# A change to a kernel

A Trainium2 kernel in Tile. Each change is traced through the code before it is run; then its result is given, and at the end why.

## The inputs

From the reference program:

~~~python
D_MODEL = 1024
BATCH = 1
SEQ = 1024
DEPTH = 2
N_A_LAYERS = DEPTH // 2
N_B_LAYERS = DEPTH - N_A_LAYERS
HG_HEADS = 8
HG_DIM = D_MODEL // HG_HEADS
HG_CHUNK = 32
SW_Q_HEADS = 16
SW_KV_HEADS = 4
SW_HEAD_DIM = D_MODEL // SW_Q_HEADS
SW_GROUP = SW_Q_HEADS // SW_KV_HEADS
SW_WINDOW = 128
REL_BUCKETS = 32
REL_MAX_DIST = 128
FFN_DIM = 2816
CONV_WIDTH = 3
ALPHA = (2.0 * DEPTH) ** 0.25
BETA = (8.0 * DEPTH) ** -0.25
LN_EPS = 1e-5
RMS_EPS = 1e-6
kernel_name = "yoco_hgrn2_swa_sink_convffn"
_drawn_inputs = setup_inputs
def setup_inputs(seed: int = 0) -> dict:
    key = jax.random.key(seed)
    ks = jax.random.split(key, 24)
    D, F = D_MODEL, FFN_DIM
    kv_dim = SW_KV_HEADS * SW_HEAD_DIM
    nrm = jax.random.normal
    x = nrm(ks[0], (BATCH, SEQ, D), jnp.float32)
    hgrn_w_in = nrm(ks[1], (N_A_LAYERS, D, 4 * D), jnp.float32) * D ** -0.5
    hgrn_w_in = hgrn_w_in.at[..., 2 * D:3 * D].multiply(BETA)
    hgrn_lb_logits = nrm(ks[2], (N_A_LAYERS + 1, D), jnp.float32) * 0.5
    hgrn_gnorm_w = 1.0 + 0.02 * nrm(ks[3], (N_A_LAYERS, HG_DIM), jnp.float32)
    hgrn_w_out = nrm(ks[4], (N_A_LAYERS, D, D), jnp.float32) * D ** -0.5 * BETA
    swa_w_q = nrm(ks[5], (N_B_LAYERS, D, D), jnp.float32) * D ** -0.5
    swa_sinks = nrm(ks[6], (N_B_LAYERS, SW_Q_HEADS), jnp.float32) * 0.5
    swa_w_out = nrm(ks[7], (N_B_LAYERS, D, D), jnp.float32) * D ** -0.5 * BETA
    shared_w_kv = nrm(ks[8], (D, 2 * kv_dim), jnp.float32) * D ** -0.5
    shared_w_kv = shared_w_kv.at[:, kv_dim:].multiply(BETA)
    rel_bias = nrm(ks[9], (REL_BUCKETS, SW_Q_HEADS), jnp.float32) * 0.5
    ffn_w_in = nrm(ks[10], (DEPTH, D, 2 * F), jnp.float32) * D ** -0.5 * BETA
    ffn_conv_w = nrm(ks[11], (DEPTH, CONV_WIDTH, 2 * F), jnp.float32) * CONV_WIDTH ** -0.5
    ffn_conv_b = nrm(ks[12], (DEPTH, 2 * F), jnp.float32) * 0.02
    ffn_w_out = nrm(ks[13], (DEPTH, F, D), jnp.float32) * F ** -0.5 * BETA
    ln_mix_g = 1.0 + 0.02 * nrm(ks[14], (DEPTH, D), jnp.float32)
    ln_mix_b = 0.02 * nrm(ks[15], (DEPTH, D), jnp.float32)
    ln_ffn_g = 1.0 + 0.02 * nrm(ks[16], (DEPTH, D), jnp.float32)
    ln_ffn_b = 0.02 * nrm(ks[17], (DEPTH, D), jnp.float32)
    return {"x": x, "hgrn_w_in": hgrn_w_in, "hgrn_lb_logits": hgrn_lb_logits,
            "hgrn_gnorm_w": hgrn_gnorm_w, "hgrn_w_out": hgrn_w_out,
            "swa_w_q": swa_w_q, "swa_sinks": swa_sinks, "swa_w_out": swa_w_out,
            "shared_w_kv": shared_w_kv, "rel_bias": rel_bias,
            "ffn_w_in": ffn_w_in, "ffn_conv_w": ffn_conv_w, "ffn_conv_b": ffn_conv_b,
            "ffn_w_out": ffn_w_out, "ln_mix_g": ln_mix_g, "ln_mix_b": ln_mix_b,
            "ln_ffn_g": ln_ffn_g, "ln_ffn_b": ln_ffn_b}
def setup_inputs(seed=0):
    import zlib
    import numpy as np
    out = dict(_drawn_inputs(seed))
    spreads = {}
    factors = {'hgrn_lb_logits': 4.483,
     'hgrn_gnorm_w': 25.717,
     'swa_sinks': 37.944,
     'rel_bias': 4.733,
     'ffn_conv_b': 8.0}
    for name, (base, spread) in spreads.items():
        noise = np.random.default_rng([zlib.crc32(name.encode()), seed]).standard_normal(out[name].shape)
        drawn = base * np.exp(spread * noise) if base else spread * noise
        out[name] = __import__('jax').numpy.asarray(drawn.astype(out[name].dtype))
    for name, factor in factors.items():
        out[name] = (out[name] * factor).astype(out[name].dtype)
    return out
~~~

## The kernel

This version passes the check below. Parts that the changes do not touch are left out, as marked.

~~~python
from contextlib import ExitStack, nullcontext
import numpy as np
import concourse.bass as bass
import concourse.tile as tile
from concourse import mybir
from concourse._compat import with_exitstack
from concourse.masks import make_identity
F32 = mybir.dt.float32
F32R = mybir.dt.float32r
U8 = mybir.dt.uint8
AF = mybir.ActivationFunctionType
ALU = mybir.AluOpType
P = 128
S = 1024
D = 1024
NB = S // P
KC = D // P
BL = 32
NH = 8
FF = 2816
NF = FF // P
ALPHA = float(4.0 ** 0.25)
# ... lines 23 to 43 left out
class Order:
    def __init__(self):
        self.t = 0.0
        self.chains = []
    def spawn(self, gen, delay=0.0):
        task = [self.t + delay, gen]
        self.chains.append(task)
        return task
    def step(self, task):
        try:
            wait = next(task[1])
            task[0] = self.t + wait
        except StopIteration:
            task[1] = None
            self.chains.remove(task)
    def tick(self):
        for task in sorted(self.chains, key=lambda k: k[0]):
# ... lines 61 to 63 left out
        for task in tasks:
# ... lines 65 to 67 left out
def trunk(ctx: ExitStack, tc: tile.TileContext, a: dict, out: bass.AP):
    nc = tc.nc
    PS = bass.MemoryType.PSUM
    od = Order()
    EN = mybir.EngineType
    cp = ctx.enter_context(tc.tile_pool(name="cp", bufs=1))
    sm = ctx.enter_context(tc.tile_pool(name="sm", bufs=2))
# ... lines 75 to 77 left out
    drp = ctx.enter_context(tc.tile_pool(name="drp", bufs=1, space=bass.MemoryType.DRAM))
    cp.tile([P, 224], F32, name="pad0")
    T = cp.tile([P, 2, KC, S], F32R, name="T")
    HL = cp.tile([P, 12 * 1024], F32R, name="HL")
    ident = cp.tile([P, P], F32, name="ident")
    nhalf = cp.tile([P, 1], F32, name="nhalf")
    par = cp.tile([P, 81], F32, name="par")
    cwt = cp.tile([P, 2, 4, 2 * NF], F32, name="cwt")
    lbt = cp.tile([P, 2, NH], F32, name="lbt")
    msk = cp.tile([P, 7 * BL + P], U8, name="msk")
    cp.tile([P, 120], F32, name="pad1")
    h2d = drp.tile([P, 8, D], F32, name="h2d")
    ynd = drp.tile([P, 8, D], F32, name="ynd")
    gd = drp.tile([P, NF, S], F32, name="gd")
    rbd = drp.tile([16, 2 * P], F32, name="rbd")
    lmd = drp.tile([2, 2, D], F32, name="lmd")
    bsd = [drp.tile([P, FF // 256, 2, D], F32, name=f"bsd{l}") for l in range(2)]
    def psmm():
        return mmp.tile([P, 512], F32, name="psmm")
    def psax():
        return axp.tile([P, 1024], F32, name="psax")
    def urgent():
        return tc.high_priority(offset=300)
# ... lines 101 to 110 left out
        for view, src in loads(raw):
# ... lines 112 to 119 left out
    def split_into(hl, raw, eng=None):
# ... lines 121 to 128 left out
    def col_unit(w, c0, eng=None):
        wv = w.rearrange("(kc p) c -> p kc c", p=P)
        hl = unit(lambda r: [(r.rearrange("p (k c) -> p k c", k=KC), wv[:, :, c0:c0 + P])], eng)
        return hl.rearrange("p h (k c) -> p h k c", k=KC)
    def mm3(ps, st, mv, start, stop, n=512, group=True):
        free = dict(skip_group_check=not group)
        nc.tensor.matmul(ps, st(0), mv(0), start=start, stop=False, **free)
# ... lines 136 to 141 stand in the diff
    def tr(ps, src):
        nc.tensor.transpose(ps, src, ident)
        od.t += 0.109
    def proj_T(hl, half, ps):
# ... lines 146 to 155 left out
    def split(hi, lo, src, eng=None):
        nc.scalar.copy(hi, src)
        return low_part(lo, src, hi, eng)
    def split_scaled(hi, lo, src, scale):
        nc.scalar.activation(hi, src, AF.Copy, scale=scale)
        nc.vector.scalar_tensor_tensor(lo, src, scale, hi.bitcast(F32), op0=ALU.mult, op1=ALU.subtract)
    half_stats = {}
    def ln_half(tb, i):
        if tb not in half_stats:
            half_stats[tb] = sm.tile([P, 2, 6], F32, name="st", bufs=8)
        nc.vector.bn_stats(half_stats[tb][:, i, :], Y[:, tb, i * 512:(i + 1) * 512])
    def ln_stats(tb):
        st = half_stats.pop(tb)
        mv = sm.tile([P, 2], F32, name="mv")
# ... lines 170 to 176 left out
        ps = psax()
        for kc in range(KC):
            tr(ps[:, kc * P:(kc + 1) * P], Y[:, tb, kc * P:(kc + 1) * P])
        ts = slice(tb * P, (tb + 1) * P)
        split(T[:, 0, :, ts], T[:, 1, :, ts], ps.rearrange("p (k t) -> p k t", k=KC))
    def ln_by_rows(tb, rows, dst, n=1):
        y = Y[:, tb, :]
        mv, rs = ln_stats(tb)
        parts = [slice(h * D // n, (h + 1) * D // n) for h in range(n)]
        for hs in parts:
            nc.vector.scalar_tensor_tensor(y[:, hs], y[:, hs], mv[:, 0:1], rows[0][:, hs],
                                           op0=ALU.subtract, op1=ALU.mult)
        for hs in parts:
# ... lines 190 to 197 left out
        ts = slice(t0 * P, t1 * P)
# ... lines 199 to 202 left out
    def out_unit(rows, u, eng=None):
        hl = unit(out_loads(rows, 0, (2 * u, 2 * u + 1)), eng)
# ... lines 205 to 208 left out
        first = ring["raw"]
# ... lines 210 to 216 left out
    def out_part(ps, us, tb, kcs, first=0, last=KC - 1):
        for kc in kcs:
            mm3(ps, lambda j: T[:, j, kc, tb * P:(tb + 1) * P], lambda j: us[kc][:, j, :], kc == first, kc == last)
            od.tick()
    def out_proj(us, begun, raws, rows, resid, ff, ln):
        tasks, late = [], []
        for tb in range(NB):
            nc.sync.dma_start(Y[:, tb, :], resid(tb))
        ff.row_loads()
        for tb, ps in enumerate(begun):
# ... lines 227 to 252 left out
    sub, add = ALU.subtract, ALU.add
    tt = nc.vector.tensor_tensor
# ... lines 255 to 257 left out
    class Up:
        def __init__(self, l, pool, rx):
            self.l, self.rx = l, rx
            self.wv = a["ffn_w_in"][l].rearrange("(kc p) c -> p kc c", p=P)
            first = pool.tile([P, 2, 2, 4, 512], F32R, name="TX")
            self.pair = first
            self.TX = [first[:, 0], first[:, 1], pool.tile([P, 2, 4, 512], F32R, name="TZ")]
            self.W, self.raw, self.pieces, self.turned = {}, {}, 0, set()
            self.lows, self.ahead, self.sums = [], None, list(range(FF // 128))
# ... lines 267 to 338 left out
        def weight_steps(self, fc):
            blocks, r1, r2 = self.raw.pop(fc)
            b11, b21, b12, b22 = r1[:, 0], r1[:, 1], r2[:, 0], r2[:, 1]
# ... lines 342 to 345 left out
            tt(b12, b22, b12, op=sub)
            tt(b22, b22, b11, op=sub)
            tt(b21, b21, b22, op=sub)
            yield
# ... lines 350 to 374 stand in the diff
                      3: lambda j, k: TX[1][:, j, k, :], 4: lambda j, k: T[:, j, 4 + k, 512:],
                      5: lambda j, k: T[:, j, k, 512:], 6: lambda j, k: TX[0][:, j, k, :],
# ... lines 377 to 385 left out
        def chained(self, p, fc, banks):
            A, B, M = [banks.get(i) for i in (1, 2, 5)]
            C = Y[:, 2 * (fc % 2):2 * (fc % 2) + 2, :]
            C11, C21, C12, C22 = C[:, 0, :512], C[:, 0, 512:], C[:, 1, :512], C[:, 1, 512:]
            self.product(p, fc, {2: B, 5: M, 3: M}.get(p, A), first=p in (1, 2, 5), group=p == 2)
            ahead, lows = self.ahead, self.lows
            if p == 3:
                tt(C12, C12, M, op=add)
                self.second = self.convolve(3, fc, C)
                if fc + 2 < NF:
                    self.ahead = ahead = self.weight_steps(fc + 2)
# ... lines 397 to 425 stand in the diff
            elif p == 1:
                nc.scalar.copy(C11, A)
                next(self.silu)
                next(self.silu, None)
        def begun(self, p, fc, ps, banks):
            C = Y[:, 2 * (fc % 2):2 * (fc % 2) + 2, :]
            C11, C21, C12, C22 = C[:, 0, :512], C[:, 0, 512:], C[:, 1, :512], C[:, 1, 512:]
# ... lines 433 to 443 left out
        def collect(self, p, fc, ps):
            C = Y[:, 2 * (fc % 2):2 * (fc % 2) + 2, :]
# ... lines 446 to 461 left out
        def convolve(self, p, fc, C):
# ... lines 463 to 468 left out
            for sh in (1, 2):
                nc.vector.scalar_tensor_tensor(c[:, sh:], u[:, :S - sh], cwt[:, l, 2 - sh, ci:ci + 1],
                                               c[:, sh:], op0=ALU.mult, op1=ALU.add)
            yield
            if part == 0:
# ... lines 474 to 480 stand in the diff
            ax = [tiles[i % 2][:, i // 2 * 512:(i // 2 + 1) * 512] for i in range(4)]
            for (p, fc), ps in zip([(p, fc) for p in (4, 5) for fc in range(2)], ax):
# ... lines 483 to 506 left out
            for p, fc in todo:
# ... lines 508 to 516 left out
                elif fc == 2 or fc == 3 and p == 1:
                    own = held[fc].get({6: 1, 7: 1, 4: 1, 3: 5}.get(p, p))
                    self.product(p, fc, own, first=p in (1, 2, 5), group=p == 2)
                    self.begun(p, fc, own, held[fc])
                    if p == 3:
# ... lines 522 to 528 stand in the diff
                if fc == NF - 1 and p in (5, 2, 4):
                    down.ahead.append(down.operands(0, len(down.ahead)))
            for _ in self.second:
                pass
    class Down:
        H = NF // 2
        ORDER = [1, 2, 5, 6, 7, 3, 4]
        def __init__(self, l, raw):
# ... lines 537 to 543 stand in the diff
            self.raw = self.raw[:3 - n] + [pool.tile([P, 1024], F32, name="rd")] + self.raw[3 - n:]
        def block_a(self, dst, k, ar, ac):
            nc.sync.dma_start(dst, gd[:, ac * self.H + k, ar * 512:(ar + 1) * 512])
# ... lines 547 to 552 left out
        def operands(self, i, k):
# ... lines 554 to 592 left out
            else:
                hl = T[:, (j - 7) // 4, (j - 7) % 4 * 2:(j - 7) % 4 * 2 + 2, :]
            hl = hl.rearrange("p h (b n) -> p h b n", b=2)
            split(hl[:, 0], hl[:, 1], x)
            return hl
# ... lines 598 to 610 stand in the diff
                task = ln(tb if p == 3 else tb + 4, self)
# ... lines 612 to 651 stand in the diff
    x = a["x"][0]
# ... lines 653 to 658 stand in the diff
                                    w_iv[:, 4 * u:4 * u + 4, 2 * D + h * P:2 * D + (h + 2) * P])])
        def one_load(h, g):
# ... lines 661 to 667 stand in the diff
            ps = psmm()
            proj_tok(us, tp, ps)
            return nc.scalar.copy(VT[0][:, :, 2 * tp:2 * tp + 2].rearrange("p e t c -> p t e c"),
# ... lines 671 to 673 left out
        one = hp.tile([P, P], F32, name="one")
        nc.gpsimd.memset(one, 1.0)
        A = hp.tile([P, NB, P], F32, name="A")
        nc.gpsimd.memset(A, 0.0)
        Ab = hp.tile([P, NB, BL], F32, name="Ab")
        nc.gpsimd.memset(Ab, 0.0)
# ... lines 680 to 686 stand in the diff
            def x_load(tb):
                nc.sync.dma_start(X[:, tb, :], x[tb * P:(tb + 1) * P, :])
            def x_block(tb):
                ps = psax()
                for kc in range(KC):
                    tr(ps[:, kc * P:(kc + 1) * P], X[:, tb, kc * P:(kc + 1) * P])
# ... lines 693 to 699 stand in the diff
            def x_pair(tb):
# ... lines 701 to 705 left out
            mf = hp.tile([P, 7 * BL + P], F32, name="fg")
            with tc.manual_schedule(engines={EN.PE, EN.SP, EN.Activation, EN.DVE}):
# ... lines 708 to 726 left out
                us = [hl.rearrange("p h (k c) -> p h k c", k=4)]
                x_block(0)
# ... lines 729 to 734 stand in the diff
                for tb in range(4, 6):
                    x_load(tb)
                rawf = one_load(0, 1)
                for tb in range(6, NB):
# ... lines 739 to 767 left out
        def conv_params():
            yield 290.0
            crs = []
            for l in range(2):
                for k in range(2):
                    cr = hp.tile([88, P], F32, name="cr", bufs=4)
                    for j in range(2):
                        q = 2 * k + j
                        src = a["ffn_conv_w"][l, q] if q < 3 else a["ffn_conv_b"][l]
                        nc.sync.dma_start(cr[44 * j:44 * (j + 1), :], src.rearrange("(c p) -> c p", p=P))
                    crs.append((l, k, cr))
            rb = hp.tile([32, 16], F32, name="rb")
            nc.sync.dma_start(rb, a["rel_bias"])
# ... lines 781 to 795 stand in the diff
        pools = {3: ExitStack(), 6: ExitStack()}
        SX = {}
        for p in (3, 6):
            SX[p] = pools[p].enter_context(tc.tile_pool(name=f"sx{p}", bufs=1, side="right", reuse_waits="tile")).tile(
                [P, 2, 4, 512], F32R, name=f"sx{p}")
        SX[7] = HL[:, :4096].rearrange("p (h k n) -> p h k n", h=2, k=4)
        blocks = lambda t: t.rearrange("p (k t) -> p k t", k=KC)
        for tb in range(4):
# ... lines 804 to 811 stand in the diff
            split(SX[3][:, 0, :, ts], SX[3][:, 1, :, ts], a12)
            split(SX[7][:, 0, :, ts], SX[7][:, 1, :, ts], a21)
        ring8 = HL[:, 4096:].rearrange("p (s h n) -> p s h n", s=8, h=2)
        pairs = [("fq", 1), ("g", 1), ("fq", 2), ("v", 2), ("fq", 3), ("g", 3), ("fq", 4), ("v", 4), ("fq", 5),
# ... lines 816 to 894 left out
        bank = {}
# ... lines 896 to 899 left out
        dest = {}
        H0, H1 = slice(0, 512), slice(512, 1024)
        def product(n, p):
            kind, h = pairs[n]
            if p == 1:
                bank[n] = {1: psmm()}
                if kind == "fq":
# ... lines 907 to 913 stand in the diff
                    dest[n] = [VT[h // 2][:, i].rearrange("p a b -> p (a b)") for i in range(2)]
            if p in (2, 5):
                bank[n][p] = psmm()
# ... lines 917 to 927 left out
            M = bank[n].get(5)
# ... lines 929 to 947 left out
                        state["kp"] = hp.tile([P, S], F32, name="kp")
# ... lines 949 to 958 left out
            if p == (3 if n < N - 1 else 4):
                if kind == "fq":
                    weights["out"][h] = D1, D0, state["kp"]
                    state["projected"] = h
                    if state["done"] == h - 1:
                        od.step(chain)
                elif kind == "v":
# ... lines 966 to 980 stand in the diff
                rv = r.rearrange("p (c b t) -> p c b t", b=P // BL, t=n)
# ... lines 982 to 999 left out
            def put(ps, m):
                pv = ps.rearrange("p (c t) -> p c t", c=NB)
                for b in range(P // (2 * m)):
# ... lines 1003 to 1008 stand in the diff
                q, k, Tm, off = level
                nq, nk = into or (q, k)
                view = lambda t, u: t.rearrange("p (b u m) -> p b u m", u=2, m=m)[:, :, u, :]
                tv = Tm[:, off:off + 2 * nb].rearrange("p (b u) -> p b u", u=2)
# ... lines 1013 to 1019 stand in the diff
                        nc.scalar.copy(view(nk, 1), view(k, 1))
                noff = 0 if i == 0 else off + 2 * nb
                last = nc.vector.tensor_tensor(tot[:, noff:noff + nb], tv[:, :, 0], tv[:, :, 1], op=ALU.mult)
# ... lines 1023 to 1041 stand in the diff
            column_sums(sums0, r0, 32)
            column_sums(sums1, r1, 16)
            column_sums(sums2, r2.rearrange("p j b u -> p (j b u)"), 16)
# ... lines 1045 to 1049 left out
            for j in range(2):
                dst = Ab.rearrange("p c (b u) -> p c b u", u=4)[:, :, :, 2:]
                place(dst, 2 + j, sums2[:, j * P:(j + 1) * P].rearrange("p (c b u) -> p c b u", c=NB, u=2), fours)
# ... lines 1053 to 1059 stand in the diff
            update(4)
            update(5, (qp, kp))
            place(Ab, 5, part(ps[:, :256]))
            place(Ab, 6, part(ps[:, 512:768]))
# ... lines 1064 to 1103 stand in the diff
                if c:
                    mm32(ps[:, cs], qp[:, cs], St[:, c, :], start=False)
            og = hp.tile([P, NB, P], F32, name="og")
            ss = sm.tile([P, NB], F32, name="ss")
            pv = ps.rearrange("p (c t) -> p c t", c=NB)
            for c in range(NB):
                nc.scalar.activation(og[:, c, :], pv[:, c, :], AF.Square, accum_out=ss[:, c:c + 1])
            nc.gpsimd.tensor_scalar(ss, ss, 1.0 / P, RMS_EPS, op0=ALU.mult, op1=ALU.add)
# ... lines 1112 to 1119 stand in the diff
                                                                   op0=ALU.mult, op1=ALU.mult)
            if h < NH - 1:
                gated(GT[h], slice(0, S))
# ... lines 1123 to 1125 left out
            else:
                for t in range(0, NB, 2):
                    ts = slice(t * P, (t + 2) * P)
# ... lines 1129 to 1132 left out
        rows1 = lambda k: [(0, P, wo[k * P:(k + 1) * P, :])]
        out_us = []
# ... lines 1135 to 1145 stand in the diff
            ts = (H0, H1)[half]
            ps = psmm()
            proj_T(w0[kind], half, ps)
            if kind == "f":
                forget(first[0], ts, ps, 0)
# ... lines 1151 to 1157 stand in the diff
            load_second(0)
            begin("f", 1)
# ... lines 1160 to 1163 left out
            for tb in range(4, NB):
                ts = slice(tb * P, (tb + 1) * P)
# ... lines 1166 to 1180 left out
            for n, p in seq[:-3]:
# ... lines 1182 to 1188 left out
                elif (n, p) == (N - 1, 6):
                    pools[6].close()
                    again = tc.tile_pool(name="ra", bufs=1, side="right", reuse_waits="tile")
                    RA = pools[6].enter_context(again).tile([P, 4, S], F32, name="RA")
                    for j in range(2):
                        nc.sync.dma_start(RA[:, 2 * j:2 * j + 2, :], hod[:, 2 * j:2 * j + 2, :])
                elif (n, p) == (N - 1, 7):
# ... lines 1196 to 1216 stand in the diff
                    b = place[N, (1, 1, 1, 1, (2, 0)[half])[min(k, 4)]]
                    mm3(ps, lambda j: ring8[:, b, j, k % 4 * P:k % 4 * P + P],
                        lambda j: T[:, j, k, half * 512:(half + 1) * 512], k == 0, k == KC - 1)
# ... lines 1220 to 1239 stand in the diff
            begun.append(ps[:, (tb - 4) * 512:(tb - 3) * 512])
            out_part(begun[tb], us, tb, range(KC - 1))
        od.finish([chain])
        pools[6].close()
        pools[3].close()
    Y = ctx.enter_context(tc.tile_pool(name="yp", bufs=1, side="right", reuse_waits="tile")).tile(
        [P, 8, D], F32, name="Y")
    def ffn(l, begun, us, late, rows, resid, end_rows, ln):
        with tc.tile_pool(name=f"t{l}", bufs=1, reuse_waits="tile") as pool:
            tail["R"] = pool.tile([P, 3, 1024], F32R, name="HT")
            raws, parts = late
            down = Down(l, raws)
            with tc.tile_pool(name=f"u{l}", bufs=1, reuse_waits="tile") as pu:
                up = Up(l, pu, raws)
# ... lines 1254 to 1260 stand in the diff
        return ln_mid(tb)
    lns = ffn(0, begun, us, late, rows1, lambda tb: x[tb * P:(tb + 1) * P, :],
              (a["ln_ffn_g"][0], a["ln_ffn_b"][0]), ln_next)
    with tc.tile_pool(name="at", bufs=1, reuse_waits="tile") as at:
# ... lines 1265 to 1269 left out
        at.tile([P, 112], F32, name="pad")
# ... lines 1271 to 1404 left out
        begun = []
# ... lines 1406 to 1524 left out
        ln_by_rows(tb, [down.free_rows(j) for j in range(2)], out[0, tb * P:(tb + 1) * P, :], 2 if tb == NB - 1 else 1)
# ... lines 1526 to 1545 left out
~~~

## The check

Each version is built for the chip and then run in the instruction-level simulator with its race detector on. The run must end, and the outputs must be finite and agree with the reference within bounds. A version can fail by a data race, a semaphore race, a deadlock, NaN or inf, wrong values, a read of memory that it has not written, or a refusal by the build. The simulator fills memory that was never written with NaN and refuses most reads of bytes that still belong to an earlier tile. Tile gives a tile its slot at its first write; tiles of one tag take their slots in the order in which the code first writes them, while other ready work may be reordered; a deadlock over slots is found when the kernel is built.

## Change 1, to the kernel above

~~~diff
--- before.py
+++ after.py
@@ -136,6 +136,40 @@
         nc.tensor.matmul(ps, st(0), mv(1), start=False, stop=False, **free)
         nc.tensor.matmul(ps, st(1), mv(0), start=False, stop=stop, **free)
         od.t += 3 * n / 2365.0
+    class Rows:
+        LAG = 16
+        def __init__(self):
+            self.queue, self.count, self.last = [], 0, {}
+        def half(self, g, ps, key, st, mv, i, j, start, stop):
+            r = slice(64 * g, 64 * g + 64)
+            made = nc.tensor.matmul(ps, st(i)[r], mv(j)[r], start=start, stop=stop, skip_group_check=True)
+            before = self.last.get(key)
+            if before is not None and before[0] != g:
+                tc.add_manual_dep(made.ins, before[1].ins.name,
+                                  mybir.DependencyInfo(mybir.DependencyClass.Sync, mybir.DependencyReason.DATA),
+                                  reason="rows")
+            self.last[key] = g, made
+        def upper(self, now):
+            while self.queue and (now is None or self.queue[0][0] <= now):
+                _, args, after = self.queue.pop(0)
+                if args:
+                    self.half(1, *args)
+                if after:
+                    after()
+                if args:
+                    break
+        def mm3(self, ps, key, st, mv, start, stop):
+            for n, (i, j) in enumerate(((0, 0), (0, 1), (1, 0))):
+                self.half(0, ps, key, st, mv, i, j, start and n == 0, False)
+                self.queue.append((self.count + self.LAG, (ps, key, st, mv, i, j, False, stop and n == 2), None))
+                self.upper(self.count)
+                self.count += 1
+            od.t += 3 * 512 / 2390.0
+        def then(self, f):
+            self.queue.append((self.queue[-1][0], None, f))
+        def flush(self):
+            while self.queue:
+                self.upper(None)
     def mm32(ps, lhsT, rhs, start=True, stop=True, cost=0.218, **kw):
         nc.tensor.matmul(ps, lhsT, rhs, start=start, stop=stop, **kw)
         od.t += cost
@@ -350,25 +384,22 @@
             split(blocks(1, 0), blocks(1, 1), r1, self.lows)
             yield
             split(blocks(2, 0), blocks(2, 1), r2, self.lows if fc else None)
-        def down_load(self):
-            if not self.sums:
-                return
-            i, q = divmod(self.sums[0], 2)
-            self.own = Y[:, 6, :].rearrange("p (k b n) -> p k b n", k=2, b=2)
-            for k in range(2):
-                row = (k * (FF // 256) + i) * P
-                nc.sync.dma_start(self.own[:, k], self.quarter(a["ffn_w_out"][self.l][row:row + P, :], q))
         def quarter(self, rows, q):
             return rows.rearrange("p (b q n) -> p b q n", b=2, q=2)[:, :, q, :]
-        def down_sums(self):
+        def down_sums(self, at):
             if not self.sums:
                 return
             i, q = divmod(self.sums.pop(0), 2)
-            (b11, b12), (b21, b22) = [(self.own[:, k, 0], self.own[:, k, 1]) for k in range(2)]
+            own = Y[:, 6, :].rearrange("p (k b n) -> p k b n", k=2, b=2)
+            with tc.issue_after(at.ins):
+                for k in range(2):
+                    row = (k * (FF // 256) + i) * P
+                    nc.gpsimd.dma_start(own[:, k], self.quarter(a["ffn_w_out"][self.l][row:row + P, :], q))
+            (b11, b12), (b21, b22) = [(own[:, k, 0], own[:, k, 1]) for k in range(2)]
             for x, y, z in ((b11, b12, b11), (b12, b22, b12), (b22, b22, b11), (b21, b21, b22)):
-                tt(x, y, z, op=sub)
+                nc.gpsimd.tensor_tensor(x, y, z, op=sub)
             for k in range(2):
-                nc.sync.dma_start(self.quarter(bsd[self.l][:, i, k, :], q), self.own[:, k])
+                nc.gpsimd.dma_start(self.quarter(bsd[self.l][:, i, k, :], q), own[:, k])
         def product(self, p, fc, ps, first=True, group=True):
             TX = self.TX
             moving = {1: lambda j, k: T[:, j, k, :512], 2: lambda j, k: T[:, j, 4 + k, :512],
@@ -397,29 +428,27 @@
                     next(ahead)
                 if fc + 3 < NF:
                     self.weight_load(fc + 3)
-                self.down_load()
             elif p == 6:
                 nc.scalar.copy(C12, A)
                 next(self.second)
                 next(ahead, None)
                 next(self.second)
             elif p == 7:
-                nc.scalar.copy(C22, A)
+                done = nc.scalar.copy(C22, A)
                 tt(C22, C22, M, op=add)
                 next(ahead, None)
                 while lows:
                     lows.pop(0)()
                 if fc in (6, 9, 12, 15):
-                    self.down_sums()
-                    self.down_load()
+                    self.down_sums(done)
             elif p == 2:
                 tt(C11, C11, B, op=add)
                 next(self.second, None)
             elif p == 4:
-                nc.scalar.copy(C21, A)
+                done = nc.scalar.copy(C21, A)
                 self.silu = self.convolve(4, fc, C)
                 next(self.silu)
-                self.down_sums()
+                self.down_sums(done)
                 if fc == NF - 1:
                     next(self.silu)
                     next(self.silu, None)
@@ -474,7 +503,7 @@
                 nc.scalar.activation(c, c, AF.Silu)
             else:
                 tt(ca, ca, c, op=ALU.mult)
-                nc.sync.dma_start(gd[:, fc, :], ca)
+                self.stored = nc.sync.dma_start(gd[:, fc, :], ca)
         def run(self, ready, down):
             od.finish(ready[:4])
             tiles = [psax(), psax()]
@@ -522,7 +551,6 @@
                         self.second = iter([0, 0])
                         self.ahead = self.weight_steps(4)
                         next(self.ahead)
-                        self.down_load()
                 else:
                     with tc.manual_schedule(engines={EN.PE, EN.Activation, EN.DVE}):
                         self.chained(p, fc, held[fc])
@@ -537,7 +565,8 @@
             self.last = l == 1
             self.w, self.sums, self.tasks, self.ahead = a["ffn_w_out"][l], bsd[l], [], []
             self.raw = list(raw)
-        def begin(self, pool, banks):
+        def begin(self, pool, banks, after):
+            self.after = after
             self.banks = banks
             self.R = pool.tile([P, 2, self.H, 512], F32, name="R")
             n = len(self.ahead) % 3
@@ -598,13 +627,14 @@
         def evacuate(self, p, tb, ps, ln):
             lo, hi = [Y[:, t, :].rearrange("p (h n) -> p h n", h=2) for t in (tb, tb + 4)]
             both = ps.unsqueeze(1).to_broadcast([P, 2, 512])
-            if p == 1:
-                for y in (lo, hi):
-                    nc.vector.scalar_tensor_tensor(y, y, ALPHA, both, op0=ALU.mult, op1=ALU.add)
-            elif p in (6, 7):
-                tt(hi, hi, both, op=add)
-            for y in {2: [lo[:, 0]], 5: [lo[:, 1], hi[:, 1]], 6: [lo[:, 1]], 3: [lo[:, 1]], 4: [hi[:, 0]]}.get(p, []):
-                tt(y, y, ps, op=add)
+            with urgent():
+                if p == 1:
+                    for y in (lo, hi):
+                        nc.vector.scalar_tensor_tensor(y, y, ALPHA, both, op0=ALU.mult, op1=ALU.add)
+                elif p in (6, 7):
+                    tt(hi, hi, both, op=add)
+                for y in {2: [lo[:, 0]], 5: [lo[:, 1], hi[:, 1]], 6: [lo[:, 1]], 3: [lo[:, 1]], 4: [hi[:, 0]]}.get(p, []):
+                    tt(y, y, ps, op=add)
             if p in (2, 3, 4, 7):
                 ln_half(tb if p in (2, 3) else tb + 4, 0 if p in (2, 4) else 1)
             if p in (3, 4):
@@ -612,40 +642,46 @@
                 if task is not None:
                     self.tasks.append(od.spawn(task))
         def product(self, i, ln):
-            p, H = self.ORDER[i], self.H
+            p, H, rows = self.ORDER[i], self.H, self.rows
             banks = self.banks[i % 2]
-            hls, late = dict(enumerate(self.ahead)) if i == 0 else {}, H - (4 if p == 4 or self.last and p == 3 else 5)
-            if self.last and p == 4:
-                late = 0
+            hls = dict(enumerate(self.ahead)) if i == 0 else {}
+            groups = [range(4), range(4, 8), range(8, H)]
             held = []
-            steps = [(k, tb) for k in range(late) for tb in range(4)]
-            for k, tb in steps + [(k, tb) for tb in range(4) for k in range(late, H)]:
+            def done(tb):
+                if i < 2:
+                    self.later.append(lambda: self.evacuate(p, tb, banks[tb], ln))
+                elif i == 3 or self.last and p == 3:
+                    held.append(tb)
+                    if tb > 1:
+                        self.evacuate(p, held.pop(0), banks[tb - 2], ln)
+                    if tb == 3:
+                        for t in held:
+                            self.evacuate(p, t, banks[t], ln)
+                else:
+                    self.evacuate(p, tb, banks[tb], ln)
+            for k, tb in [(k, tb) for ks in groups for tb in range(4) for k in ks]:
                 if k not in hls:
                     hls[k] = self.operands(i, k)
                 hl = hls[k]
-                mm3(banks[tb], lambda j: hl[:, j, 0, tb * P:(tb + 1) * P], lambda j: hl[:, j, 1, :],
-                    k == 0, k == H - 1)
+                rows.mm3(banks[tb], (i % 2, tb), lambda j, hl=hl, tb=tb: hl[:, j, 0, tb * P:(tb + 1) * P],
+                         lambda j, hl=hl: hl[:, j, 1, :], k == 0, k == H - 1)
                 od.tick()
                 if k == H - 1:
-                    if i < 2:
-                        self.later.append(lambda p=p, tb=tb: self.evacuate(p, tb, banks[tb], ln))
-                    elif i == 3 or self.last and p == 3:
-                        held.append(tb)
-                        if tb > 1:
-                            self.evacuate(p, held.pop(0), banks[tb - 2], ln)
-                    else:
-                        self.evacuate(p, tb, banks[tb], ln)
+                    rows.then(lambda tb=tb: done(tb))
                 yield
-            for tb in held:
-                self.evacuate(p, tb, banks[tb], ln)
         def run(self, end_rows, ln):
-            self.later = [lambda tb=tb: nc.sync.dma_start(Y[:, tb, :], ynd[:, tb, :]) for tb in (0, 4, 1, 5, 2, 6, 3, 7)]
+            def row_load(tb):
+                with tc.issue_after(self.after.ins):
+                    nc.sync.dma_start(Y[:, tb, :], ynd[:, tb, :])
+            self.later = [lambda tb=tb: row_load(tb) for tb in (0, 4, 1, 5, 2, 6, 3, 7)]
+            self.rows = Rows()
             for i in range(7):
                 for n, _ in enumerate(self.product(i, ln)):
                     if n % 4 == 3 and 44 * i + n > 8 and self.later:
                         self.later.pop(0)()
                     if i == 5 and n == 20:
                         row_tiles([self.free_rows(j) for j in range(2)], *end_rows)
+            self.rows.flush()
             return self.tasks
         def free_rows(self, j):
             return self.R[:, 0, 2 * j:2 * j + 2, :].rearrange("p a n -> p (a n)")
@@ -653,6 +689,7 @@
     w_in = a["hgrn_w_in"][0]
     w_iv = w_in.rearrange("(kc p) c -> p kc c", p=P)
     hod = drp.tile([P, 6, S], F32, name="hod")
+    ctx.enter_context(tc.tile_pool(name="rpad", bufs=1, side="right")).tile([P, 8], F32, name="rpad")
     with tc.tile_pool(name="hp", bufs=1, reuse_waits="tile") as hp:
         def v_load(h, u):
             return load(lambda r: [(r.rearrange("p (k c) -> p k c", k=4),
@@ -661,7 +698,7 @@
             c0 = g * D + h * P
             return load(lambda r: [(r.rearrange("p (k c) -> p k c", k=KC), w_iv[:, :, c0:c0 + P])])
         VT, GT = {}, {}
-        state = {"first": -1, "turned": -1, "summed": -1, "done": -1, "values": 1, "projected": -1}
+        state = {"first": -1, "turned": -1, "summed": -1, "wide": -1, "done": -1, "values": 1, "projected": -1}
         def v_block(us, tp):
             if tp == 0:
                 VT[0] = hp.tile([P, 2, NB, P], F32, name="V")
@@ -680,7 +717,7 @@
         xpool = ExitStack()
         X = xpool.enter_context(tc.tile_pool(name="xp", bufs=1, side="right", reuse_waits="tile")).tile(
             [P, NB, D], F32, name="X")
-        XF = {tb: hp.tile([P, S], F32, name=n) for tb, n in enumerate(("kp", "og", "G0", "G1", "qp", "tot", "St", "kd"))}
+        XF = {tb: hp.tile([P, S], F32, name=n) for tb, n in enumerate(("kp", "og", "gt1", "gt2", "qp", "tot", "St", "kd"))}
         with tc.tile_pool(name="ep", bufs=1, reuse_waits="tile") as ep:
             pr = ep.tile([81, P], F32, name="pr")
             turned_x = {}
@@ -693,7 +730,18 @@
                 ts, part = slice(tb * P, (tb + 1) * P), ps.rearrange("p (k t) -> p k t", k=KC)
                 cast = nc.scalar.copy(T[:, 0, :, ts], part)
                 turned_x[tb] = cast, low_part(T[:, 1, :, ts], part, T[:, 0, :, ts], None)
-                nc.scalar.copy(XF[tb], ps)
+                if tb < 4:
+                    copies[tb] = ps
+                    if tb:
+                        x_copy(tb)
+                else:
+                    a21, s1 = XF[tb][:, :512], XF[tb][:, 512:]
+                    nc.scalar.copy(a21, ps[:, :512])
+                    tt(s1, a21, ps[:, 512:], op=add)
+                    tt(a21, XF[tb - 4][:, :512], a21, op=sub)
+            copies = {}
+            def x_copy(tb):
+                nc.vector.tensor_copy(XF[tb], copies[tb])
             def x_single(tb):
                 yield 0.0
                 x_block(tb)
@@ -729,6 +777,7 @@
                 for _ in range(16):
                     tr(ps[:, :P], ident)
                 us.append(split_into(hl_at(3), raw1).rearrange("p h (k c) -> p h k c", k=4))
+                x_copy(0)
                 ahead = [od.spawn(x_single(1), 1.2), od.spawn(x_pair(2), 3.0)]
                 v_block(us, 0)
                 od.finish(ahead)
@@ -781,15 +830,13 @@
             oh = hp.tile([32, 2 * P], F32, name="oh")
             nc.sync.dma_start(oh, a["onehot"])
             yield 12.0
-            for l, k, cr in crs:
-                ps = psax()
-                nc.tensor.transpose(ps[:, :88], cr, ident[:88, :88])
-                nc.vector.tensor_copy(cwt[:, l, 2 * k:2 * k + 2, :], ps[:, :88].rearrange("p (a b) -> p a b", a=2))
-                yield 1.0
             ps = psax()
-            nc.tensor.matmul(ps[:16, :2 * P], rb, oh, start=True, stop=True)
+            for i, (l, k, cr) in enumerate(crs):
+                nc.tensor.transpose(ps[:, 88 * i:88 * i + 88], cr, ident[:88, :88])
+            nc.tensor.matmul(ps[:16, 512:512 + 2 * P], rb, oh, start=True, stop=True)
+            nc.vector.tensor_copy(cwt.rearrange("p a b c -> p (a b c)"), ps[:, :4 * 88])
             rl = hp.tile([16, 2 * P], F32, name="oh")
-            nc.vector.tensor_copy(rl, ps[:16, :2 * P])
+            nc.vector.tensor_copy(rl, ps[:16, 512:512 + 2 * P])
             yield 1.0
             nc.sync.dma_start(rbd, rl)
         params = od.spawn(conv_params())
@@ -804,8 +851,6 @@
             ts = slice(tb * P, (tb + 1) * P)
             hf, sf = blocks(XF[tb]), blocks(XF[tb + 4])
             a11, a12, a21, s1 = hf[:, :4], hf[:, 4:], sf[:, :4], sf[:, 4:]
-            tt(s1, a21, s1, op=add)
-            tt(a21, a11, a21, op=sub)
             tt(a11, s1, a11, op=sub)
             tt(a12, a12, a11, op=sub)
             split(SX[6][:, 0, :, ts], SX[6][:, 1, :, ts], a11)
@@ -907,7 +952,7 @@
                     assert state["first"] >= h - 1
                     dest[n] = hp.tile([P, S], F32, name="fg"), hp.tile([P, S], F32, name="qs")
                 elif kind == "g":
-                    dest[n] = [hp.tile([P, S], F32, name=f"G{(h + i) % 2}") for i in range(2)]
+                    dest[n] = [hp.tile([P, S], F32, name=f"gt{(h + i) % 3}") for i in range(2)]
                     GT[h], GT[h + 1] = dest[n]
                 else:
                     VT[h // 2] = hp.tile([P, 2, NB, P], F32, name="V")
@@ -966,15 +1011,19 @@
                     od.spawn(turn_values(h))
         def turn_values(h):
             for e in range(2):
-                yield (0.5, 3.0)[e]
+                yield (0.5, 1.5)[e]
                 v = VT[h // 2][:, e]
                 ps = psax()
                 for c in range(NB):
                     tr(ps[:, c * P:(c + 1) * P], v[:, c, :])
-                nc.scalar.copy(v, ps.rearrange("p (c t) -> p c t", c=NB))
+                with urgent():
+                    nc.scalar.copy(v, ps.rearrange("p (c t) -> p c t", c=NB))
+                yield 1.5
                 state["values"] = h + e
         weights = {"out": {}}
         def recur(h, qs, fg, kp):
+            SP = {0: (7.5, 4.4, 4.4, 2.8, 2.8, 3.2, 8.0), NH - 1: (7.0, 4.2, 4.2, 2.4, 2.6, 2.6, 8.0)}.get(
+                h, (7.0, 5.0, 5.0, 2.8, 2.8, 3.2, 8.0))
             qp = hp.tile([P, S], F32, name="qp")
             tot = hp.tile([P, S], F32, name="tot")
             def column_sums(ps, r, n):
@@ -1003,6 +1052,13 @@
                     o = 2 * m * b
                     nc.scalar.copy(A[o:o + m, :, o + m:o + 2 * m], pv[o:o + m, :, o + m:o + 2 * m])
             level = [qp, kp, fg, 0]
+            kept = []
+            def again():
+                if h < NH - 1:
+                    return psax()
+                if not kept:
+                    kept.append(psax())
+                return kept[0]
             def update(i, into=None):
                 m = 1 << i
                 nb = S // (2 * m)
@@ -1013,7 +1069,7 @@
                 with urgent() if i else nullcontext():
                     newest[0] = nc.vector.tensor_tensor(view(nq, 1), view(q, 1),
                                                         tv[:, :, 0:1].to_broadcast([P, nb, m]), op=ALU.mult)
-                    (nc.gpsimd if i else nc.vector).tensor_tensor(view(nk, 0), view(k, 0),
+                    (nc.gpsimd if 0 < i and h < NH - 1 else nc.vector).tensor_tensor(view(nk, 0), view(k, 0),
                                                                   tv[:, :, 1:2].to_broadcast([P, nb, m]), op=ALU.mult)
                     if into:
                         nc.scalar.copy(view(nq, 0), view(q, 0))
@@ -1023,19 +1079,20 @@
                 level[:] = nq, nk, tot, noff
                 return last
             yield 0.0
-            r0 = hp.tile([P, S], F32, name="St")
-            nc.vector.tensor_tensor(r0, qs, kp, op=ALU.mult)
-            nc.vector.tensor_tensor(qp, qs, fg, op=ALU.mult)
-            r1 = hp.tile([P, S // 2], F32, name="kd")
-            nc.vector.tensor_tensor(r1, kp[:, 0::2], qp[:, 1::2], op=ALU.mult)
-            update(0)
-            r2 = hp.tile([P, 2, S // 4, 2], F32, name="og")
-            for j in range(2):
-                nc.vector.tensor_tensor(r2[:, j], kp[:, j::4].unsqueeze(2).to_broadcast([P, S // 4, 2]),
-                                        qp.rearrange("p (b u) -> p b u", u=4)[:, :, 2:], op=ALU.mult)
-            update(1)
+            with urgent() if h == 0 else nullcontext():
+                r0 = hp.tile([P, S], F32, name="St")
+                nc.vector.tensor_tensor(r0, qs, kp, op=ALU.mult)
+                nc.vector.tensor_tensor(qp, qs, fg, op=ALU.mult)
+                r1 = hp.tile([P, S // 2], F32, name="kd")
+                nc.vector.tensor_tensor(r1, kp[:, 0::2], qp[:, 1::2], op=ALU.mult)
+                update(0)
+                r2 = hp.tile([P, 2, S // 4, 2], F32, name="og" if h < NH - 1 else "gt2")
+                for j in range(2):
+                    nc.vector.tensor_tensor(r2[:, j], kp[:, j::4].unsqueeze(2).to_broadcast([P, S // 4, 2]),
+                                            qp.rearrange("p (b u) -> p b u", u=4)[:, :, 2:], op=ALU.mult)
+                update(1)
             state["first"] = h
-            yield {0: 7.5, NH - 1: 8.0}.get(h, 5.0)
+            yield SP[0]
             ps = psax()
             sums0, sums1, sums2 = ps[:, :256], ps[:, 256:384], ps[:, 512:768]
             part = lambda t: t.rearrange("p (c t) -> p c t", c=NB)
@@ -1053,7 +1110,7 @@
             place(Ab, 4, part(ps[:, 768:]))
             q2, k2 = hp.tile([P, S], F32, name="St"), hp.tile([P, S], F32, name="kd")
             update(3, (q2, k2))
-            yield 4.2
+            yield SP[1]
             ps = psax()
             scores(part(ps[:, :256]), qp, kp)
             scores(part(ps[:, 512:768]), q2, k2)
@@ -1064,40 +1121,40 @@
             for b in range(P // BL):
                 bs = slice(b * BL, (b + 1) * BL)
                 nc.scalar.copy(A[bs, :, bs], Ab[bs])
-            yield 4.2
+            yield SP[2]
             pss = psax(), psax()
             wide_scores(pss[0], 32, q2, k2)
             wide_scores(pss[1], 64, qp, kp)
             update(6)
             for ps, m in zip(pss, (32, 64)):
                 put(ps, m)
-            yield 2.2
+            state["wide"] = h
+            yield SP[3]
             off = level[3]
-            ps = psax()
+            ps = again()
             for c in range(NB):
                 cs = slice(c * P, (c + 1) * P)
                 tr(ps[:, cs], kp[:, cs])
             kd = hp.tile([P, S], F32, name="kd")
-            nc.scalar.copy(kd, ps)
+            with urgent():
+                nc.scalar.copy(kd, ps)
             state["turned"] = h
-            yield 2.2
+            yield SP[4]
             while state["values"] < h:
                 yield 0.3
             V = VT[h // 2][:, h % 2]
-            ps = psax()
+            ps = again()
             for c in range(NB - 1):
                 cs = slice(c * P, (c + 1) * P)
                 mm32(ps[:, cs], kd[:, cs], V[:, c, :])
             St = hp.tile([P, NB, P], F32, name="St")
-            for c in range(NB - 1):
-                pc = ps[:, c * P:(c + 1) * P]
-                if c == 0:
-                    nc.vector.tensor_copy(St[:, 1, :], pc)
-                else:
-                    nc.vector.scalar_tensor_tensor(St[:, c + 1, :], St[:, c, :], tot[:, off + c:off + c + 1], pc,
-                                                   op0=ALU.mult, op1=ALU.add)
-            yield 2.6
-            ps = psax()
+            with urgent():
+                nc.vector.tensor_copy(St[:, 1, :], ps[:, :P])
+                for c in range(1, NB - 1):
+                    nc.vector.scalar_tensor_tensor(St[:, c + 1, :], St[:, c, :], tot[:, off + c:off + c + 1],
+                                                   ps[:, c * P:(c + 1) * P], op0=ALU.mult, op1=ALU.add)
+            yield SP[5]
+            ps = again()
             for c in range(NB):
                 cs = slice(c * P, (c + 1) * P)
                 mm32(ps[:, cs], A[:, c, :], V[:, c, :], stop=c == 0)
@@ -1112,8 +1169,8 @@
             nc.gpsimd.tensor_tensor(ss, ss, nhalf.to_broadcast([P, NB]), op=ALU.pow)
             nc.vector.tensor_tensor(og, pv, ss.unsqueeze(2).to_broadcast([P, NB, P]), op=ALU.mult)
             state["summed"] = h
-            yield 8.0
-            ps = psax()
+            yield SP[6]
+            ps = again()
             for c in range(NB):
                 tr(ps[:, c * P:(c + 1) * P], og[:, c, :])
             gated = lambda dst, ts: nc.vector.scalar_tensor_tensor(dst, ps[:, ts], par[:, 80:81], GT[h][:, ts],
@@ -1135,11 +1192,21 @@
         def out_split(raw, u):
             hl = split_into(hl_at(u), raw)
             out_us.extend([hl[:, :, :512], hl[:, :, 512:]])
+        tasks = {}
         def every_head():
             for h in range(NH):
                 while state["projected"] < h:
                     yield 0.3
-                yield from recur(h, *weights["out"].pop(h))
+                task = tasks.pop(h, None) or recur(h, *weights["out"].pop(h))
+                for wait in task:
+                    while h == NH - 2 and state["summed"] == h and wait > 0 and not tasks:
+                        if state["projected"] > h:
+                            tasks[h + 1] = recur(h + 1, *weights["out"].pop(h + 1))
+                            next(tasks[h + 1]), next(tasks[h + 1])
+                        else:
+                            yield 0.6
+                            wait -= 0.6
+                    yield wait
                 state["done"] = h
         chain = od.spawn(every_head())
         def begin(kind, half):
@@ -1151,7 +1218,7 @@
             else:
                 nc.scalar.activation(first["fqg".index(kind)][:, ts], ps, AF.Silu)
         with tc.manual_schedule(engines={EN.PE, EN.SP}):
-            first = [hp.tile([P, S], F32, name=n) for n in ("fg", "qs", "Gx")]
+            first = [hp.tile([P, S], F32, name=n) for n in ("fg", "qs", "gt0")]
             state["kp"] = hp.tile([P, S], F32, name="kp")
             GT[0] = first[2]
             load_first(0)
@@ -1196,21 +1263,13 @@
                     out_split(oraw[0], 0)
                 elif (n, p) == (N - 1, 3):
                     oraw += [load(out_loads(rows1, 0, (2 * u, 2 * u + 1))) for u in (1, 2)]
-            while state["done"] < NH - 2:
-                od.step(chain)
-            while state["first"] < NH - 1:
-                od.step(chain)
-            again = [hp.tile([P, S], F32, name=n) for n in ("fg", "qs")]
-            for j in range(2):
-                nc.sync.dma_start(again[j], hod[:, 4 + j, :])
-            heads = [RA[:, j] for j in range(4)] + again + [GT[NH - 2]]
-            def moves(half):
+            def back(half, hs):
                 ts = slice(512 * half, 512 * half + 512)
-                for h in (0, 2):
-                    split(T[:, 0, h:h + 2, ts], T[:, 1, h:h + 2, ts], RA[:, h:h + 2, ts])
-                for h in range(4, NH - 1):
-                    split(T[:, 0, h, ts], T[:, 1, h, ts], heads[h][:, ts])
-            GT[NH - 1] = hp.tile([P, S], F32, name="G1")
+                for h in hs:
+                    n = 2 if h < 4 else 1
+                    src = RA[:, h:h + n, ts] if h < 4 else heads[h - 4][:, ts].unsqueeze(1)
+                    split(T[:, 0, h:h + n, ts], T[:, 1, h:h + n, ts], src)
+            GT[NH - 1] = hp.tile([P, S], F32, name="gt1")
             for half in range(2):
                 ps = psmm()
                 for k in range(KC):
@@ -1220,20 +1279,27 @@
                     od.tick()
                 nc.scalar.activation(GT[NH - 1][:, (H0, H1)[half]], ps, AF.Silu)
                 if half == 0:
-                    moves(0)
+                    back(0, (0, 2))
                     for u in (1, 2):
                         out_split(oraw[u], u)
+            while state["first"] < NH - 1:
+                od.step(chain)
+            heads = [hp.tile([P, S], F32, name=n) for n in ("fg", "qs")]
+            for j in range(2):
+                nc.sync.dma_start(heads[j], hod[:, 4 + j, :])
+            heads.append(GT[NH - 2])
+            back(0, range(4, NH - 1))
         od.finish([params])
         out_split(load(out_loads(rows1, 0, (6, 7))), 3)
         late = late_begin(rows1)
         us = out_us
-        begun = []
-        for tb in range(4):
-            begun.append(psmm())
-            out_part(begun[tb], us, tb, range(KC - 1))
+        begun = [psmm() for _ in range(4)]
+        for hs in (range(4), range(4, KC - 1)):
+            for tb in range(4):
+                out_part(begun[tb], us, tb, hs)
         with tc.issue_after(newest[0].ins):
-            moves(1)
-        while state["summed"] < NH - 1:
+            back(1, (0, 2, *range(4, NH - 1)))
+        while state["wide"] < NH - 1:
             od.step(chain)
         ps = psax()
         for tb in range(4, 6):
@@ -1254,7 +1320,7 @@
                 lns = out_proj(us, begun, parts, rows, resid, up, up.ln)
                 up.run(lns, down)
             with tc.tile_pool(name=f"d{l}", bufs=1, reuse_waits="tile") as pd:
-                down.begin(pd, up.pairs)
+                down.begin(pd, up.pairs, up.stored)
                 return down.run(end_rows, ln)
     def ln_next(tb, down):
         ln_by_rows(tb, [down.free_rows(j) for j in range(2)], h2d[:, tb, :])
~~~

### Trace

1. Hunks, in order.
- `Rows` splits each K=128 matmul into partitions 0:64 and 64:128, the upper half queued 16 matmuls later.
- `down_sums` moves to GpSimd and loads `Y[:, 6, :]` itself; `down_load` goes.
- `stored` keeps the last `gd` store; `begin` and `row_load` use it.
- `evacuate` becomes urgent; `Down.product` groups k as 4, 4, 3 and defers evacuation by `then`.
- `rpad` adds 32 bytes on the right side.
- Tags `G0/G1/Gx` become `gt0/gt1/gt2`.
- `x_block` builds sums early for tb 4 to 7.
- `conv_params` uses one `psax`.
- `recur` gets delays `SP`, a kept `psax` for head 7, and `r2` under `gt2` for head 7.
- `every_head` may begin head 7 inside head 6's last delay.
- `moves` becomes `back`; the wait `done < NH - 2` goes; `summed` becomes `wide`.

2. Do the two row tiles ever meet in one PSUM bank? The Trainium skill (PSUM page) says different row tiles may not write one bank at the same time. In the first group, bank tb receives lower halves at counts 12tb to 12tb+11 and upper halves at 12tb+16 to 12tb+27. At count 16 the lower half is in bank 1 and the upper in bank 0. Group 2 begins bank 0 at 48, after its upper halves end at 27. In group 3, bank tb is lower at 96+9tb to 104+9tb and upper 16 later; bank 3 of group 2 has upper halves up to 111 and lower ones again at 123. Each change of `g` on a key also gets a `Sync` edge to the preceding matmul of that bank. Different keys are different banks, so neighbours do not collide.

3. Accumulation flags: the lower half has `start and n == 0` at k=0, so it clears the bank before any upper half. Every upper half is `False`, and the last has `stop and n == 2`. Each half contracts 64 partitions starting at 0 or 64, legal row positions. The sum over both halves is the old product.

4. Can an evacuation be traced before its last upper half? `then` copies the due count of the just-queued last half. `upper` breaks after one matmul, and the next call pops the callback. For product 0, tb=0: last lower count 104, upper at 120, callback at 121, step 40. For tb=3: 131, 147, callback at step 49, which is product 1, n=5. Deferred evacuations of product 0 run at n=43, then 3, 7, 11 of product 1, all before product 2 rewrites those banks. Product 6 ends with `flush`. The eight row loads are popped at n=11 to 39, ahead of the first evacuation. In `done`, products with `held` evacuate tb 0 at tb=2, tb 1 at tb=3, then 2 and 3: all four.

5. Could an operand slot be overwritten while queued upper halves still need it? Four operands are made at the start of a group, and the old group's halves reach about five steps in, so at most eight live at once. The visible arm `T[:, (j - 7) // 4, ...]` shows numbered slots above 7, with eight in T. The slot choice is left out; the printed lines show no conflict. At i=5, n=20 `row_tiles` writes R, which is F32 staging; the queued halves read the F32R `hl`.

6. After product 5's tb=0, `ln` may write T. Its callback comes at step 40, with about nine steps of reads left; formerly fifteen steps followed. The margin grew.

7. `down_sums`: the GpSimd `tensor_tensor` operands are all SBUF and start on the same partitions; plain DMAs are legal from GpSimd. `issue_after(at.ins)` names an ACT instruction while the block traces GpSimd ones, so it may add no edge, but the data edges on `Y[:, 6, :]` and `bsd` are Tile's own. Tile also orders successive loads, subtractions and stores. The 22 sums: one call per fc at p=4 from 3 to 21 gives 19, plus four extras, 23; the extra call returns on `if not self.sums`.

8. `row_load` waits behind `stored` on the same SP queue, and `stored` is traced earlier. That gives no cycle.

9. `x_block`: for tb 4 to 7, `a21` is copied, `s1 = a21 + ps[:, 512:]` has one PSUM input, and `a21 = XF[tb-4] - a21` needs `XF[tb-4]`, written by `x_copy`. `x_copy(0)` is traced before `x_load` of tb 4 and 5. The removed pair of `tt` lines computed the same, before `a11` was rewritten.

10. `conv_params`: four transposes end at column 352 of bank 0, and the matmul uses 512 to 767, bank 1. Column 88(2l+k)+44j+c equals the flat index of `cwt[l, 2k+j, c]`. That holds.

11. Tags: GT0=gt0, GT1=gt1, GT2=gt2, GT3=gt0, GT4=gt1, GT5=gt2, GT6=gt0, GT7=gt1. Head 7's `r2` takes gt2, whose last owner, GT5, ended with head 5. Head 6 after `summed` needs only `og`, `GT[6]` and a `psax`; head 7's early part takes `St`, `qp`, `kd`, `tot`, gt2. Keeping `r2` off `og` thus spares head 7's early part a wait for head 6's `og`.

12. The kept `psax`: head 7 holds one slot from `again()` on, and the main code holds one for tb 4 and 5. `wide` is set after `put`, so both `pss` tiles have readers traced. If the pool has two slots (its `bufs` is left out) they suffice, and re-use of the kept tile is ordered by Tile's read and write edges.

13. Is `GT[6]` gated before `back(0, range(4, NH - 1))` reads it? Formerly `done < NH - 2` forced that. Now `first < NH - 1` does not by itself: `next(tasks[h + 1])` twice sets `first` to 7 while head 6 is still in its 8.0 delay, before `gated(GT[h], slice(0, S))`. If that happens inside the final `od.step` loop, the split would read ungated silu values, a finite error.

14. When does the early start happen? It needs `projected` = 7, set late in product N-1. After that the g product of head 7 issues sixteen `mm3` with `od.tick()`, 16 × 3 × 512 / 2365 ≈ 10.4 units, more than the 8.0 remaining at most if head 6 was already summed. Then gating is traced before `back`. If head 6 becomes summed more than about 2.4 units after projection, it is not. Head 6's delays sum to 33.8 plus its own PE time, against two pairs of about 18 plus that same PE time, so it should be summed well before fq 7 ends. That favours safety but is an estimate, since head 6's start is not printed.

15. `back` itself: RA pairs at h=0, 2 give [P,2,512]; the others are unsqueezed to [P,1,512]. `back(0, (0, 2))` writes only T's first half after the g product's half 0 has read it. `begun` order with kc 0 to 3, then 4 to 6, keeps `first` on kc 0 in separate banks.

16. Weighing: no certain fault appears. The riskiest new access is the read of `GT[6]` in `back`, closed only by the sixteen ticks of step 14; if that timing failed, wrong values would be met. The row-tile writes are closed by the lag and the `Sync` edge. A pass is the forecast.

Verdict before the run: it passes the check (chance of passing: 70 in 100).

### Result

The version failed with a data race.

~~~text
PsumBankConflict: PSUM bank conflict (core 0): PE WRITE(psmm_5336) and the earlier PE WRITE(psmm_5336) both use PSUM bank 0, partitions 0-31, and nothing orders them: the earlier instruction is PE instruction #5354 and engine PE is only synchronized with PE instructions through #5318. PSUM collision: two Tensor Engine matmuls from different row tiles (stationary operands at SBUF partitions 0 and 64, tiling mode 64x128) write the same PSUM bank quadrant (partitions 0-127 and 0-127) without ordering. The PE array runs different row tiles of one tiling mode concurrently; on trn2 this is NRT error 1004 (PSUM_COLLISION) at 4 or more fp32 columns per matmul and silently wrong sums at 1-2 columns.
Prior Instruction I-8417 :  PE Matmult out=[dt.float32@psmm_5336_set:[[512, 128], [1, 512]]] in=[dt.float32r@HL_76_set+512:[[12288, 64], [1, 512]], dt.float32r@HL_76_set+1024:[[12288, 64], [1, 128]]] start_tensor_calc=False stop_tensor_calc=False tile_size=(64, 128) tile_position=(0, 0) 
Current Instruction I-8423 :  PE Matmult out=[dt.float32@psmm_5336_set:[[512, 128], [1, 512]]] in=[dt.float32r@HL_76_set+795136:[[12288, 64], [1, 512]], dt.float32r@HL_76_set+794624:[[12288, 64], [1, 128]]] start_tensor_calc=False stop_tensor_calc=False tile_size=(64, 128) tile_position=(64, 0) 
~~~

## Trying a fix

Both instructions write psmm_5336. I-8417 reads HL+1024 and HL+512, the (1, 0) term of a lower half; I-8423 is at tile_position (64, 0), the (0, 0) term of an upper half. With an empty queue, bank 0 takes lower halves at counts 0 to 11. Counts 12 to 16 add five more, and then the first upper half comes, six names after I-8417. This is the first change of `g`. `self.last` held I-8417, so `add_manual_dep` was called with `Sync`, yet PE is known complete only through #5318, before prior #5354. That call, on which step 2 relied, gave no completion wait; why is not printed. A repair that keeps one bank must supply one, or an explicit drain, at every change of row tile in that bank. An ACT read of the bank between the two writes is ordered both ways by Tile. `chained` already uses this pattern, copying a bank out before more products accumulate there. Separate banks per row tile would need eight more.

~~~diff
--- before.py
+++ after.py
@@ -77,5 +77,5 @@
     axp = ctx.enter_context(tc.tile_pool(name="axp", bufs=2, space=PS))
     drp = ctx.enter_context(tc.tile_pool(name="drp", bufs=1, space=bass.MemoryType.DRAM))
-    cp.tile([P, 224], F32, name="pad0")
+    spare = cp.tile([P, 224], F32, name="pad0")
     T = cp.tile([P, 2, KC, S], F32R, name="T")
     HL = cp.tile([P, 12 * 1024], F32R, name="HL")
@@ -143,11 +143,9 @@
         def half(self, g, ps, key, st, mv, i, j, start, stop):
             r = slice(64 * g, 64 * g + 64)
-            made = nc.tensor.matmul(ps, st(i)[r], mv(j)[r], start=start, stop=stop, skip_group_check=True)
-            before = self.last.get(key)
-            if before is not None and before[0] != g:
-                tc.add_manual_dep(made.ins, before[1].ins.name,
-                                  mybir.DependencyInfo(mybir.DependencyClass.Sync, mybir.DependencyReason.DATA),
-                                  reason="rows")
-            self.last[key] = g, made
+            if self.last.get(key, g) != g:
+                with urgent():
+                    nc.scalar.copy(spare[:, :1], ps[:, :1])
+            nc.tensor.matmul(ps, st(i)[r], mv(j)[r], start=start, stop=True, skip_group_check=True)
+            self.last[key] = g
         def upper(self, now):
             while self.queue and (now is None or self.queue[0][0] <= now):
~~~

Each change of row tile now has a write, an ACT read and a write on one bank, so the later matmul waits for ACT, which waited for the earlier one. `stop=True` has no effect on accumulation. The scratch column lies in `pad0`, which is already allocated, so no space is added. Risks are the use of that pad and a later fault, such as operand reuse or the early read of `GT[6]`, hidden so far. Chance of passing: 66 in 100.

The patched version passed the check.

The pass confirms that a read by ACT at each change of `g` supplies the missing wait; the patched version was not run on a chip. The patch cures the fault and keeps the row split and its lag. PE now waits for ACT there. Where the next product starts on a bank, the `evacuate` reads already order the writes, so that touch is spare. No run tested `stop=True` alone.

## Why change 1 failed

The Trainium skill (PSUM page) leaves software to order different row tiles in one bank; queue order does not suffice. Before the change, `mm3` used one full-height row position, so queue order protected each bank.

Chip harm is unclear: overlap would be error 1004, but the TensorE page reports in-order starts and ends, and five matmuls stand between.

The trace in hindsight. Step 2 found the right place and closed it falsely: "Each change of `g` on a key also gets a `Sync` edge to the preceding matmul of that bank." It took the recorded edge for a completion wait. Both ends are `nc.tensor.matmul`, visible in `half`, so it had to ask whether the edge would be met by queue order alone. Its lag counts recount correctly, but they are issue distances, not waits.

Step 16 repeats the error with "closed by the lag and the `Sync` edge".

The second suspicion, an ungated `GT[6]` in steps 13 and 14, rested on an estimate. The patched version leaves those lines alone and passed, so no run shows a fault there.

To carry over. When a change splits matmuls into row tiles that accumulate in one PSUM bank, check that each switch of row tile has a real semaphore wait or an explicit drain; a recorded same-engine dependency edge or a fixed issue lag does not by itself show that there is one.
